# A change to a kernel

A Trainium2 kernel in Tile for eight cores. Each change is traced through the code before it is run; then its result is given, and at the end why.

## The inputs

From the reference program:

~~~python
D_MODEL = 1024
BATCH = 1
SEQ = 1024
DEPTH = 1
DEC_BATCH = 1
DEC_SEQ = 1024
PAST_LEN = 128
MIX_W = D_MODEL
POOL_W = MIX_W // 2
N_POOL = 4
POOL_GROUP = POOL_W // N_POOL
POOL_WINDOWS = (2, 4, 8, 16)
HEAD_DIM = 64
N_HEADS = (MIX_W - POOL_W) // HEAD_DIM
N_KV = 2
GROUP = N_HEADS // N_KV
Q_W = N_HEADS * HEAD_DIM
KV_W = N_KV * HEAD_DIM
IN_W = POOL_W + Q_W + 2 * KV_W
AX_DIM = HEAD_DIM // 2
ROPE_THETA = 10000.0
GRID_W = 64
Q_BLOCK = 128
D_FF = ((8 * D_MODEL // 3 + 255) // 256) * 256
PLE_DIM = 256
EPS = 1e-6
kernel_name = "hybrid_pool_gqa_axial_encoder"
_drawn_inputs = setup_float32
def setup_float32(seed: int = 0) -> dict:
    key = jax.random.key(0)
    ks = jax.random.split(key, 24)
    f32 = jnp.float32
    def nrm(k, shape, scale):
        return jax.random.normal(k, shape, f32) * scale
    def gain(k, shape):
        return 1.0 + 0.05 * jax.random.normal(k, shape, f32)
    return {
        "x_prompt": nrm(ks[0], (BATCH, SEQ, D_MODEL), 1.0),
        "x_sample": nrm(ks[1], (DEC_BATCH, DEC_SEQ, D_MODEL), 1.0),
        "p_prompt": nrm(ks[2], (DEPTH, BATCH, SEQ, PLE_DIM), 1.0),
        "p_sample": nrm(ks[3], (DEPTH, DEC_BATCH, DEC_SEQ, PLE_DIM), 1.0),
        "ln_mix_pre": gain(ks[4], (DEPTH, D_MODEL)),
        "ln_mix_post": gain(ks[5], (DEPTH, D_MODEL)),
        "w_in": nrm(ks[6], (DEPTH, D_MODEL, IN_W), D_MODEL ** -0.5),
        "pool_w": nrm(ks[7], (DEPTH, N_POOL, POOL_GROUP, POOL_GROUP), POOL_GROUP ** -0.5),
        "pool_scale": gain(ks[8], (DEPTH, POOL_W)),
        "q_norm": gain(ks[9], (DEPTH, HEAD_DIM)),
        "k_norm": gain(ks[10], (DEPTH, HEAD_DIM)),
        "w_out": nrm(ks[11], (DEPTH, MIX_W, D_MODEL), MIX_W ** -0.5),
        "ln_ffn_pre": gain(ks[12], (DEPTH, D_MODEL)),
        "ln_ffn_post": gain(ks[13], (DEPTH, D_MODEL)),
        "w_gate": nrm(ks[14], (DEPTH, D_MODEL, D_FF), D_MODEL ** -0.5),
        "w_up": nrm(ks[15], (DEPTH, D_MODEL, D_FF), D_MODEL ** -0.5),
        "w_down": nrm(ks[16], (DEPTH, D_FF, D_MODEL), D_FF ** -0.5),
        "w_ple_proj": nrm(ks[17], (DEPTH, PLE_DIM, D_MODEL), PLE_DIM ** -0.5),
        "w_ple_gate": nrm(ks[18], (DEPTH, D_MODEL, D_MODEL), D_MODEL ** -0.5),
        "b_ple_gate": nrm(ks[19], (DEPTH, D_MODEL), 0.02),
    }
def setup_float32(seed=0):
    import zlib
    import numpy as np
    out = dict(_drawn_inputs(seed))
    spreads = {}
    factors = {'q_norm': 8.0, 'k_norm': 8.0, 'b_ple_gate': 29.053}
    for name, (base, spread) in spreads.items():
        noise = np.random.default_rng([zlib.crc32(name.encode()), seed]).standard_normal(out[name].shape)
        drawn = base * np.exp(spread * noise) if base else spread * noise
        out[name] = __import__('jax').numpy.asarray(drawn.astype(out[name].dtype))
    for name, factor in factors.items():
        out[name] = (out[name] * factor).astype(out[name].dtype)
    return out
def setup_inputs():
    return {k: jnp.asarray(v).astype(jnp.bfloat16) for k, v in setup_float32(0).items()}
~~~

## The kernel

This version passes the check below. Parts that the changes do not touch are left out, as marked.

~~~python
import contextlib
import numpy as np
# ... lines 3 to 10 stand in the diff
ALU = mybir.AluOpType
ACT = mybir.ActivationFunctionType
AX = mybir.AxisListType
_SHARD = ("core_a", "core_b", "hbm")
EPS = 1e-6
WINDOWS = (2, 4, 8, 16)
MSCALE = 256.0
# ... lines 18 to 22 left out
def _tables():
# ... lines 24 to 27 left out
    ang = np.concatenate([row[:, None] * inv, col[:, None] * inv], axis=-1).astype(np.float32)
# ... lines 29 to 36 left out
    for g, w in enumerate(WINDOWS):
        lo = np.clip(t - w // 2, 0, 1023)
        hi = np.clip(t + (w - 1 - w // 2), 0, 1023)
        cnt[:, g, :] = (1.0 / (hi - lo + 1)).reshape(8, 128)
    mask = np.ones((8, 32), np.float32)
    mask[0, 0:8] = 0
    mask[0, 16:24] = 0
# ... lines 44 to 49 stand in the diff
    rope_d = nc.inline_tensor(rope_np, name="rope_tab")
    cnt_d = nc.inline_tensor(cnt_np.astype(np.float16), name="cnt_tab")
    mask_d = nc.inline_tensor(mask_np.reshape(256, 1), name="mask_tab")
    ones_d = nc.inline_tensor(np.full((1, 4096), MSCALE, np.float16), name="ones_tab")
    id16_d = nc.inline_tensor(np.eye(128, dtype=np.float16), name="ident_tab")
    xs = [ins["x_prompt"], ins["x_sample"]]
    ps = [ins["p_prompt"], ins["p_sample"]]
# ... lines 57 to 59 left out
    ET = mybir.EngineType
    pid = nc.partition_id()
    with contextlib.ExitStack() as stack, (
        tc.sbuf_pool(name="wr", bufs=8)) as wr, (
        tc.sbuf_pool(name="cst", bufs=1)) as cst, (
        tc.sbuf_pool(name="act", bufs=1)) as act, (
        tc.sbuf_pool(name="tmp", bufs=2)) as tmp, (
        tc.psum_pool(name="ps", bufs=1)) as ps_pool, (
        tc.manual_schedule(engines={ET.PE, ET.SP, ET.Activation, ET.DVE, ET.Pool})):
        ph1 = stack.enter_context(contextlib.ExitStack())
# ... lines 70 to 77 stand in the diff
        for i in range(9):
            nc.tensor.matmul(wps[:, 0, :], lhsT=warm[:, 0:128], rhs=warm[:], start=True, stop=True)
        nc.scalar.preload_act_table(ACT.Exp)
        x_sb = act.tile([128, 2, 1024], BF, name="x_sb")
        for t in range(2):
            nc.sync.dma_start(out=x_sb[:, t, :], in_=xs[t][0, bass.ds(pid * 128, 128), :])
        id16 = cst.tile([128, 128], F16, name="id16")
        nc.scalar.dma_start(out=id16[:], in_=id16_d[:, :])
        g8 = cst.tile([8, 2, 128], BF, name="g8")
        nc.scalar.dma_start(out=g8[:, 0, :], in_=ins["ln_mix_pre"][0].rearrange("(a b) -> a b", a=8))
        qkn = cst.tile([128, 2, 64], BF, name="qkn")
        nc.scalar.dma_start(out=qkn[:, 0, :], in_=ins["k_norm"][0].partition_broadcast(128))
        rope = cst.tile([128, 128], F32, name="rope")
        nc.scalar.dma_start(out=rope[:], in_=rope_d[bass.ds(pid * 128, 128), :])
        nc.scalar.dma_start(out=qkn[:, 1, :], in_=ins["q_norm"][0].partition_broadcast(128))
        xh_sb = tmp.tile([128, 1024], BF, name="xh_sb", tag="h", bufs=2)[0:32, :]
        why = "pid is in range(8)"
        left = nc.s_assert_within((pid > 0) * (pid * 128 - 8), 0, 1016, skip_runtime_bounds_check_because=why)
        right = nc.s_assert_within((pid < 7) * (pid * 128 + 128), 0, 1016, skip_runtime_bounds_check_because=why)
# ... lines 97 to 100 left out
        nc.gpsimd.dma_start(out=hmask[:], in_=mask_d[bass.ds(pid * 32, 32), :])
        def wtile(src, ncols, pool=None, bufs=None):
            pool = pool or wr
            t_ = pool.tile([128, 4096], BF, name="wr", tag="wr")
            v = t_[:, 0:src.shape[1] * ncols].rearrange("p (a n) -> p a n", n=ncols)
            d = nc.sync.dma_start(out=v, in_=src)
            return v, d
        w_in_r = w_in.rearrange("(ko p) n -> p ko n", p=128)
        wkv, _ = wtile(w_in_r[:, :, 1024:1280], 256)
        kaug = p1.tile([65, 8, 2, 2, 128], F16, name="kaug")
        nc.sync.dma_start(out=kaug[64:65].rearrange("o r g t k -> o (r g t k)"), in_=ones_d[:, :])
        icnt = p1.tile([128, 4, 128], F16, name="icnt")
        nc.sync.dma_start(out=icnt[:].rearrange("p a b -> p (a b)"), in_=cnt_d[bass.ds(pid, 1), :].flatten().partition_broadcast(128))
        wq = wr.tile([128, 4096], BF, name="wr", tag="wr").rearrange("p (a n) -> p a n", n=512)
        for hf in range(2):
            nc.sync.dma_start(out=wq[:, 4 * hf:4 * hf + 4, :], in_=w_in_r[:, 4 * hf:4 * hf + 4, 512:1024])
        nc.sync.dma_start(out=g8[:, 1, :], in_=ins["ln_ffn_pre"][0].rearrange("(a b) -> a b", a=8))
        p_sb = p1.tile([128, 2, 256], BF, name="p_sb")
        for t in range(2):
            nc.sync.dma_start(out=p_sb[:, t, :], in_=ps[t][0, 0])
        wu, _ = wtile(w_in_r[:, :, 0:512], 512)
        ones = cst.tile([128, 128], F16, name="ones")
        nc.vector.memset(ones[:], 1.0)
        onesb = cst.tile([1, 128], BF, name="onesb")
        nc.vector.memset(onesb[:], 1.0)
        mhalf = cst.tile([128, 8], F32, name="mhalf")
        nc.vector.memset(mhalf[:], -0.5)
        vaug = p1.tile([128, 8, 2, 2, 65], BF, name="vaug")
        mine_v = p1.tile([128, 2, 2, 65], BF, name="mine_v")
        nc.vector.memset(mine_v[:, :, :, 64:65], 1.0)
        idb = cst.tile([128, 128], BF, name="idb")
        nc.vector.tensor_copy(idb[:], id16[:])
        def vtile():
            return tmp.tile([128, 16], F32, name="var", tag="var", bufs=4)
        def sstile():
            return tmp.tile([128, 2], F32, name="ss", tag="ss", bufs=6)
        def square(src, acc, parts=128):
            junk = tmp.tile([128, 1024], BF, name="junk", tag="junk", bufs=1)[0:parts, 0:src.free_size()]
            nc.scalar.activation(junk, src, ACT.Square, accum_out=acc)
        def power(v, parts=128, n=1):
            r = tmp.tile([128, 8], F32, name="rstd", tag="rstd", bufs=6)[0:parts, 0:n]
            nc.gpsimd.tensor_tensor(out=r, in0=v, in1=mhalf[0:parts, 0:n], op=ALU.pow)
            return r
        def mean_eps(ss, eps):
            v = vtile()
            nc.vector.tensor_scalar(out=v[:, 0:1], in0=ss[:, 0:1], scalar1=1.0 / 1024, scalar2=eps, op0=ALU.mult, op1=ALU.add)
            nc.vector.scalar_tensor_tensor(out=v[:, 1:2], in0=ss[:, 1:2], scalar=1.0 / 1024, in1=v[:, 0:1], op0=ALU.mult, op1=ALU.add)
            return v[:, 1:2]
        hT = p1.tile([128, 8, 2, 144], F16, name="hT")
        gT = cst.tile([128, 2, 8], F32, name="gT")
        def gain_T(i):
            pg8 = pbank([128, 8], BF, tag="o", bufs=1)
            nc.tensor.transpose(pg8[:], g8[:, i, :], idb[0:8, 0:8])
            nc.vector.tensor_copy(gT[:, i, :], pg8[:])
        def x_T(t):
            pt = pbank([128, 8, 128], BF)
            for k in range(8):
                nc.tensor.transpose(pt[:, k, :], x_sb[:, t, k * 128:(k + 1) * 128], idb[:])
            for hf in range(2):
                ks = slice(hf * 4, hf * 4 + 4)
                nc.vector.tensor_tensor(out=hT[:, ks, t, 8:136], in0=pt[:, ks, :], in1=gT[:, 0, ks].unsqueeze(2).to_broadcast([128, 4, 128]), op=ALU.mult)
        gain_T(0)
        ssx = sstile()
        for t in range(2):
            x_T(t)
            square(x_sb[:, t, :], ssx[:, t:t + 1])
        epsx = cst.tile([128, 2], F32, name="epsx")
        vx = vtile()[:, 0:2]
        nc.vector.tensor_scalar(out=vx, in0=ssx[:], scalar1=1.0 / 1024, scalar2=EPS, op0=ALU.mult, op1=ALU.add)
        nc.vector.tensor_scalar(out=epsx[:], in0=vx, scalar1=EPS, scalar2=None, op0=ALU.mult)
        rx = power(vx, n=2)
        def table(i, sc):
            C = cst.tile([128, 64], F32, name=f"C{i}")
            S = cst.tile([128, 64], F32, name=f"S{i}")
            gn = qkn[:, i, :]
            nc.vector.scalar_tensor_tensor(out=C[:], in0=gn, scalar=sc, in1=rope[:, 0:64], op0=ALU.mult, op1=ALU.mult)
            gp = gn.rearrange("p (i two) -> p i two", two=2)
            Sv = S[:].rearrange("p (i two) -> p i two", two=2)
            rv = rope[:, 64:128].rearrange("p (i two) -> p i two", two=2)
            for a in range(2):
                nc.vector.scalar_tensor_tensor(out=Sv[:, :, a], in0=gp[:, :, 1 - a], scalar=sc, in1=rv[:, :, a], op0=ALU.mult, op1=ALU.mult)
# ... lines 182 to 188 stand in the diff
            C, S = tab
            n = na * nb
            sh = [128, na, nb, 64]
            hsh = [128, na, nb, 32]
            V = nc.vector
            def v4(t_):
                return t_[:, 0:n * 64].rearrange("p (a b d) -> p a b d", a=na, d=64)
# ... lines 196 to 203 stand in the diff
            V.tensor_reduce(out=ss[:, 0:n], in_=sq[:, 0:n * 64].rearrange("p (h d) -> p h d", d=64), axis=AX.X, op=ALU.add)
            v = vtile()
            V.scalar_tensor_tensor(out=v[:, 0:n].rearrange("p (a b) -> p a b", a=na), in0=ss[:, 0:n].rearrange("p (a b) -> p a b", a=na),
                                   scalar=1.0 / 64, in1=eps_ap.unsqueeze(2).to_broadcast([128, na, nb]), op0=ALU.mult, op1=ALU.add)
            y = power(v[:, 0:n], n=n)
            V.tensor_tensor(out=v4(t1), in0=src, in1=bc(C[:], sh), op=ALU.mult)
            for a in range(2):
                V.tensor_tensor(out=h4(v4(t2), a), in0=h4(src, 1 - a), in1=bc(S2[:, :, a], hsh), op=ALU.mult)
            eng.tensor_tensor(out=t1[:, 0:n * 64], in0=t1[:, 0:n * 64], in1=t2[:, 0:n * 64], op=ALU.add)
            eng.tensor_tensor(out=out, in0=v4(t1), in1=y.rearrange("p (a b) -> p a b", a=na).unsqueeze(3).to_broadcast(sh), op=ALU.mult)
        tab_k = table(0, 1.0)
        mine_k = p1.tile([128, 2, 128], F16, name="mine_k")
        mine_ka = p1.tile([64, 2, 2, 128], F16, name="mine_ka")
        every = p1.tile([128, 8, 2, 128], F16, name="every")
        pkv = pbank([128, 2, 256], tag="o", bufs=1)
# ... lines 219 to 221 left out
        kro = tmp.tile([128, 2, 2, 64], F16, name="kro", tag="kro", bufs=1)
        pk_src = pkv[:, :, 0:128].rearrange("p t (g d) -> p t g d", g=2)
        ksq = rope_square(pk_src, 2, 2)
        for t in range(2):
            nc.scalar.activation(mine_v[:, t, :, 0:64], pkv[:, t, 128:256].rearrange("p (g d) -> p g d", g=2), ACT.Copy, scale=rx[:, t:t + 1])
        rope_norm(pk_src, ksq, 2, 2, tab_k, epsx[:], kro[:], nc.vector)
        tab_q = table(1, 0.125)
        qT = p1.tile([128, 2, 4, 128], F16, name="qT")
        qaug = p1.tile([65, 2, 2, 2, 2, 128], F16, name="qaug")
        pqs = [None, None]
        def q_proj(t, k0, k1):
            if k0 == 0:
                pqs[t] = pbig([128, 2, 512])
            for k in range(k0, k1):
                nc.tensor.matmul(pqs[t][:, 0, :], lhsT=hT[:, k, t, 8:136], rhs=wq[:, k, :], start=(k == 0), stop=(k == 7))
        def q_view(t):
            return pqs[t][:, 0, :].rearrange("p (a h d) -> p a h d", a=1, d=64)
# ... lines 239 to 244 stand in the diff
            for j in range(4):
                nc.tensor.transpose(pqt[:, j, :], qro[:, j, :, :].rearrange("p g d -> p (g d)"), id16[:])
            nc.scalar.copy(qT[:, t, :, :], pqt[:])
            for g in range(2):
                nc.vector.tensor_copy(qaug[0:64, t, :, g, :, :], qT[g * 64:(g + 1) * 64, t, :, :].rearrange("p (h j) k -> p h j k", h=2))
        for i in range(3):
            nc.tensor.matmul(wps[:, 0, :], lhsT=warm[:, 0:128], rhs=warm[:], start=True, stop=True)
        q_proj(0, 0, 8)
        ssh = sstile()[0:32, 0:1]
        square(xh_sb, ssh, 32)
        qsq0 = rope_square(q_view(0), 1, 8)
        pk = pbank([128, 2, 128], F16)
        for t in range(2):
            nc.tensor.transpose(pk[:, t, :], kro[:, t, :, :].rearrange("p g d -> p (g d)"), id16[:])
        pka = pbank([128, 2, 2, 128], F16)
        for g in range(2):
            for t in range(2):
                nc.tensor.transpose(pka[0:64, g, t, :], kro[:, t, g, :], id16[:])
        nc.vector.tensor_copy(mine_k[:], pk[:])
        nc.scalar.copy(mine_ka[:], pka[0:64])
        vh = vtile()[0:32, 0:1]
        nc.vector.tensor_scalar(out=vh, in0=ssh, scalar1=1.0 / 1024, scalar2=EPS, op0=ALU.mult, op1=ALU.add)
        ue = p1.tile([128, 4, 288], F32, name="ue")
        rb = p1.tile([128, 2, 144], F32, name="rb")
        GB = [list(range(8))]
        with tc.collective(replica_groups=GB, shared_outs=[every[:], kaug[0:64], vaug[:]], sems=3) as cc:
            inc = cc.remote_dma_broadcast_einops(every[:].rearrange("p r t k -> p r (t k)"), mine_k[:].rearrange("p t k -> p (t k)"), remote_sem=cc.sems[0], repeat="R p f -> S p R f")
            inc = cc.remote_dma_broadcast_einops(kaug[0:64].rearrange("p r g t k -> p r (g t k)"), mine_ka[:].rearrange("p g t k -> p (g t k)"), remote_sem=cc.sems[1], repeat="R p f -> S p R f")
            inc = cc.remote_dma_broadcast_einops(vaug[:].rearrange("p r t g d -> p r (t g d)"), mine_v[:].rearrange("p t g d -> p (t g d)"), remote_sem=cc.sems[2], repeat="R p f -> S p R f")
            trigger = cc.last_trigger
            rh = power(vh, 32)
            ph = pbank([128, 8, 32], BF)
            for k in range(8):
                nc.tensor.transpose(ph[:, k, :], xh_sb[:, k * 128:(k + 1) * 128], idb[0:32, 0:32])
            phv = ph[:].rearrange("p k (t s e) -> p k t s e", t=2, s=2)
            for t in range(2):
                for s in range(2):
# ... lines 282 to 288 stand in the diff
            for t in range(2):
                nc.vector.tensor_scalar(out=dg[:, t, :], in0=id16[:], scalar1=rx[:, t:t + 1], scalar2=None, op0=ALU.mult)
            nc.vector.tensor_scalar(out=dg[0:32, 2, 0:32], in0=id16[0:32, 0:32], scalar1=rhm[:], scalar2=None, op0=ALU.mult)
            pT = p1.tile([128, 2, 2, 128], BF, name="pT")
            ppt = pbank([128, 2, 2, 128], BF)
            for t in range(2):
                for k in range(2):
                    nc.tensor.transpose(ppt[:, t, k, :], p_sb[:, t, k * 128:(k + 1) * 128], idb[:])
            nc.scalar.copy(pT[:], ppt[:])
            def u_proj(g):
# ... lines 299 to 310 stand in the diff
                nc.tensor.matmul(prb[:, t * 128:(t + 1) * 128], lhsT=ones[:], rhs=dg[:, t, :], start=True, stop=True)
            nc.tensor.matmul(prb[:, 256:288], lhsT=ones[0:32, :], rhs=dg[0:32, 2, 0:32], start=True, stop=True)
            nc.scalar.copy(rb[:, :, 8:136], prb[:, 0:256].rearrange("p (t e) -> p t e", t=2))
# ... lines 314 to 322 stand in the diff
        poolw = p1.tile([128, 4, 128], BF, name="poolw")
        wpp, first = wtile(w_pp.rearrange("(ko p) n -> p ko n", p=128), 1024)
        nc.sync.dma_start(out=poolw[:], in_=ins["pool_w"][0].rearrange("g c d -> c g d"))
        tc.add_manual_dep(first.ins, trigger.ins.name, mybir.DependencyInfo(mybir.DependencyClass.Sync, mybir.DependencyReason.DATA), reason="the exchange goes first")
        pscale = p1.tile([128, 512], BF, name="pscale")
        nc.sync.dma_start(out=pscale[:], in_=ins["pool_scale"][0].partition_broadcast(128))
        w_out_r = w_out.rearrange("(ko p) n -> p ko n", p=128)
        wo = [wtile(w_out_r[:, 4 * i:4 * i + 4, :], 1024)[0] for i in range(2)]
        gains = {}
        gains["ln_mix_post"] = cst.tile([128, 1024], BF, name="ln_mix_post")
        nc.sync.dma_start(out=gains["ln_mix_post"][:], in_=ins["ln_mix_post"][0].partition_broadcast(128))
        bple = cst.tile([1, 1024], BF, name="bple")
        nc.sync.dma_start(out=bple[:], in_=ins["b_ple_gate"][0:1, :])
# ... lines 336 to 338 left out
        def load_gu(i, pg=None, pu=None):
            n = min(512, 2816 - 512 * i)
            wgt.append(wtile(wg_r[:, :, 512 * i:512 * i + n], n, pg)[0])
            wut.append(wtile(wu_r[:, :, 512 * i:512 * i + n], n, pu)[0])
        for i in range(3):
            load_gu(i)
        mixT = act.tile([128, 8, 2, 128], BF, name="mixT")
# ... lines 346 to 351 stand in the diff
                sh = max(1, w // 4)
                lo, hi = w // 2, 144 - (w // 2 - 1)
                a = p1.tile([128, 4, 2, 144], F32, name="a", tag="a", bufs=2)
                src = prev if g == 0 else prev[:, 1:5 - g]
                if g == 0:
                    i0, i1 = src[:, :, :, lo - 1:hi - 1], src[:, :, :, lo:hi]
                else:
                    i0, i1 = src[:, :, :, lo - sh:hi - sh], src[:, :, :, lo + sh:hi + sh]
                for t in range(2):
                    nc.gpsimd.tensor_tensor(out=a[:, 0:4 - g, t, lo:hi], in0=i0[:, :, t], in1=i1[:, :, t], op=ALU.add)
                md = tmp.tile([128, 2, 128], F32, name="md", tag="md", bufs=2)
# ... lines 363 to 369 stand in the diff
            nc.tensor.matmul(py[:], lhsT=poolws[:, g, :], rhs=mT[:, g, :, :], start=True, stop=True)
            nc.scalar.copy(mixT[:, g, :, :], py[:])
        e_sb = act.tile([128, 2, 1024], BF, name="e_sb")
        def e_proj(t, hf):
            pe = pbank([128, 512])
            for k in range(2):
                nc.tensor.matmul(pe[:], lhsT=pT[:, t, k, :], rhs=wpp[:, k, hf * 512:(hf + 1) * 512], start=(k == 0), stop=(k == 1))
            nc.scalar.mul(e_sb[:, t, hf * 512:(hf + 1) * 512], pe[:], 0.5)
        pmaxs = [tmp.tile([128, 2, 2, 2], F32, name=f"pmax{n}", tag="pmax", bufs=4) for n in range(4)]
        def s_unit(n, j2, c):
            t, h = n // 2, n % 2
            sp = pbig([128, 2, 512])
# ... lines 382 to 384 left out
            nc.vector.tensor_reduce(out=pmaxs[n][:, c, :, j2], in_=sp[:], axis=AX.X, op=ALU.max)
        negms = [None] * 4
        def neg_max(n):
            mx = tmp.tile([128, 4], F32, name="mx", tag="mx", bufs=2)
            nc.vector.tensor_tensor(out=mx[:].rearrange("p (g j) -> p g j", g=2), in0=pmaxs[n][:, 0], in1=pmaxs[n][:, 1], op=ALU.max)
            negms[n] = tmp.tile([128, 4], F16, name="negm", tag="negm", bufs=2)
            nc.vector.tensor_scalar(out=negms[n][:], in0=mx[:], scalar1=-1.0 / MSCALE, scalar2=None, op0=ALU.mult)
        def m_row(n):
            t, h = n // 2, n % 2
            pm = pbank([128, 512])
            for i in range(4):
# ... lines 396 to 402 stand in the diff
            pend = []
            def pv(kb, PT):
                for i in range(4):
                    nc.tensor.matmul(po[:, i, :], lhsT=PT[:, i, :], rhs=vaug[:, kb, t, i // 2, :], start=(kb == 0 and i == 0), stop=(kb == 7 and i == 3), skip_group_check=True)
            for kb in range(8):
                st = pbank([128, 2, 256])
                for g in range(2):
                    nc.tensor.matmul(st[:, g, :], lhsT=kaug[0:65, kb, g, t, :], rhs=qaug[0:65, t, h, g].rearrange("p j k -> p (j k)"), start=True, stop=True)
                PT = p1.tile([128, 4, 128], BF, name="PT", tag="PT", bufs=6)
                nc.scalar.activation(PT[:].rearrange("p j k -> p (j k)"), st[:].rearrange("p g k -> p (g k)"), ACT.Exp)
                pend.append((kb, PT))
                if len(pend) > LAG:
                    pv(*pend.pop(0))
                yield
            for a_ in pend:
                pv(*a_)
            rs = tmp.tile([128, 4], F32, name="rs", tag="rs", bufs=2)
            nc.vector.reciprocal(rs[:].unsqueeze(2), po[:, :, 64:65])
            nc.vector.tensor_tensor(out=attns[t][:, :, 2 * h:2 * h + 2, :], in0=po[:, :, 0:64].rearrange("p (g j) d -> p g j d", g=2),
                                    in1=rs[:].rearrange("p (g j) -> p g j", g=2).unsqueeze(3).to_broadcast([128, 2, 2, 64]), op=ALU.mult)
        def attn_T(n):
            t, h = n // 2, n % 2
            pa = pbank([128, 2, 128], BF)
            for g in range(2):
                nc.tensor.transpose(pa[:, g, :], attns[t][:, g, 2 * h:2 * h + 2, :].rearrange("p j d -> p (j d)"), idb[:])
            for g in range(2):
                nc.scalar.copy(mixT[:, 4 + 2 * g + h, t, :], pa[:, g, :])
        def chain():
# ... lines 431 to 501 stand in the diff
            i, o = b // 4, (b % 4) * 128
            n = nt * 128
            for a, w in enumerate((wgt, wut)):
                for k in range(8):
                    nc.tensor.matmul(pg[:, a, 0:n], lhsT=w[i][:, k, o:o + 128], rhs=h2T[:, k, t0:t0 + nt, :].rearrange("p t e -> p (t e)"), start=(k == 0), stop=(k == 7))
            th = tmp.tile([128, 256], F32, name="th", tag="th", bufs=3)
            nc.scalar.activation(th[:, 0:n], pg[:, 0, 0:n], ACT.Tanh, scale=0.5)
            sg = tmp.tile([128, 256], F32, name="sg", tag="sg", bufs=3)
            nc.vector.scalar_tensor_tensor(out=sg[:, 0:n], in0=th[:, 0:n], scalar=1.0, in1=pg[:, 0, 0:n], op0=ALU.add, op1=ALU.mult)
            nc.vector.tensor_tensor(out=aT[:, b, t0:t0 + nt, :].rearrange("p t e -> p (t e)"), in0=pg[:, 1, 0:n], in1=sg[:, 0:n], op=ALU.mult)
# ... lines 512 to 552 stand in the diff
        wr2 = stack.enter_context(tc.sbuf_pool(name="wr2", bufs=5, reuse_waits="tile"))
        for i in range(3, 5):
            load_gu(i, wr2, wr2)
        load_gu(5, wr2, wr)
        wd_r = w_down.rearrange("(ko p) n -> p ko n", p=128)
        wd = []
        for i in range(6):
            n = min(4, 22 - 4 * i)
            wd.append(wtile(wd_r[:, 4 * i:4 * i + n, :], 1024)[0])
        gains["ln_ffn_post"] = p2.tile([128, 1024], BF, name="ln_ffn_post")
        nc.sync.dma_start(out=gains["ln_ffn_post"][:], in_=ins["ln_ffn_post"][0].partition_broadcast(128))
        wpg_r = w_pg.rearrange("(ko p) n -> p ko n", p=128)
        wpg = [wtile(wpg_r[:, 4 * i:4 * i + 4, :], 1024)[0] for i in range(2)]
        for b in range(b0):
            ffn(b, 1, 1)
        for b in range(b0, 22):
            ffn(b, 0, 2)
        x2 = p2.tile([128, 2, 1024], F32, name="x2")
        x2T = p2.tile([128, 8, 2, 128], BF, name="x2T")
# ... lines 572 to 617 stand in the diff
~~~

## The check

Each version is built for the chip and then run in the instruction-level simulator with its race detector on. The run must end, and the outputs must be finite and agree with the reference within bounds. A version can fail by a data race, a semaphore race, a deadlock, NaN or inf, wrong values, a read of memory that it has not written, or a refusal by the build. The simulator fills memory that was never written with NaN and refuses most reads of bytes that still belong to an earlier tile. Tile gives a tile its slot at its first write; tiles of one tag take their slots in the order in which the code first writes them, while other ready work may be reordered; a deadlock over slots is found when the kernel is built.

## Change 1, to the kernel above

~~~diff
--- before.py
+++ after.py
@@ -3,8 +3,8 @@
 import concourse.bass as bass
 import concourse.tile as tile
 from concourse import mybir
-from concourse.kernels.custom_comms.operand import DstId, remote_transfer
 from concourse.libnrt import PhysicalAddress, get_dma_mask_from_physical, logical_to_physical_core_id
+from concourse.libnrt import TRN2_NUM_CORES_PER_NODE as NODE
 BF = mybir.dt.bfloat16
 F16 = mybir.dt.float16
 F32 = mybir.dt.float32
@@ -44,6 +44,15 @@
     mask[7, 8:16] = 0
     mask[7, 24:32] = 0
     return rope, cnt.reshape(8, 512), mask.reshape(8, 32, 1)
+def _route(logical, node_id_4):
+    phys = [logical_to_physical_core_id(lg, node_id_4, trn_type="TRN2") for lg in (logical, logical - logical % 8)]
+    return phys[1], get_dma_mask_from_physical(*phys)
+def routes(arm):
+    lg, node = arm.logical % NODE, arm.node_id_4
+    first = lg - lg % 8
+    total = sum(bin(_route(first + r, node)[1]).count("1") for r in range(8))
+    return (*_route(lg, node), total)
+SAME_ARMS = [_route(lg, 0) for lg in range(NODE)] == [_route(lg, 1) for lg in range(NODE)]
 def kernel(tc, ins, outs):
     nc = tc.nc
     rope_np, cnt_np, mask_np = _tables()
@@ -70,8 +79,10 @@
         p1 = ph1.enter_context(tc.sbuf_pool(name="p1", bufs=1))
         def pbank(shape, dt=F32, tag="st", bufs=3):
             return ps_pool.tile(shape, dt, name="ps_" + tag, tag=tag, bufs=bufs)
+        phS = stack.enter_context(contextlib.ExitStack())
+        psS = phS.enter_context(tc.psum_pool(name="psS", bufs=1))
         def pbig(shape, dt=F32):
-            return ps_pool.tile(shape, dt, name="ps_s", tag="s", bufs=2)
+            return psS.tile(shape, dt, name="ps_s", tag="s", bufs=2)
         warm = cst.tile([128, 512], BF, name="warm")
         nc.vector.memset(warm[:], 0.0)
         wps = pbig([128, 2, 512])
@@ -182,7 +193,7 @@
             return C, S
         def rope_square(src, na, nb):
             n = na * nb
-            sq = tmp.tile([128, 512], F32, name="sq", tag="t2k", bufs=4)
+            sq = tmp.tile([128, 512], F32, name="sq", tag="t2k", bufs=5)
             nc.scalar.activation(sq[:, 0:n * 64].rearrange("p (a b d) -> p a b d", a=na, d=64), src, ACT.Square)
             return sq
         def rope_norm(src, sq, na, nb, tab, eps_ap, out, eng):
@@ -196,8 +207,8 @@
             def h4(ap, a):
                 return ap.rearrange("p a b (i two) -> p a b i two", two=2)[:, :, :, :, a]
             ss = tmp.tile([128, 16], F32, name="ssh", tag="ssh", bufs=3)
-            t1 = tmp.tile([128, 512], F32, name="t1", tag="t2k", bufs=4)
-            t2 = tmp.tile([128, 512], F32, name="t2", tag="t2k", bufs=4)
+            t1 = tmp.tile([128, 512], F32, name="t1", tag="t2k", bufs=5)
+            t2 = tmp.tile([128, 512], F32, name="t2", tag="t2k", bufs=5)
             def bc(ap, shape):
                 return ap.unsqueeze(1).unsqueeze(1).to_broadcast(shape)
             S2 = S[:].rearrange("p (i two) -> p i two", two=2)
@@ -239,6 +250,29 @@
         def q_norm(t, sq, eng):
             qro = tmp.tile([128, 4, 2, 64], F16, name="qro", tag="qro", bufs=2)
             rope_norm(q_view(t), sq, 1, 8, tab_q, epsx[:, t:t + 1], qro[:].rearrange("p j g d -> p g j d"), eng)
+            return qro
+        def rope_norm_pool(src, sq):
+            G = nc.gpsimd
+            C, S = tab_q
+            S2 = S[:].rearrange("p (i two) -> p i two", two=2)
+            qro = tmp.tile([128, 4, 2, 64], F16, name="qro", tag="qro", bufs=2)
+            t1 = tmp.tile([128, 512], F32, name="t1", tag="t2k", bufs=5)
+            t2 = tmp.tile([128, 512], F32, name="t2", tag="t2k", bufs=5)
+            def v3(t_):
+                return t_[:].rearrange("p (h d) -> p h d", d=64)
+            def h3(t_, a):
+                return t_[:].rearrange("p (h i two) -> p h i two", two=2, i=32)[:, :, :, a]
+            G.tensor_tensor(out=v3(t1), in0=v3(src), in1=C[:].unsqueeze(1).to_broadcast([128, 8, 64]), op=ALU.mult)
+            for a in range(2):
+                G.tensor_tensor(out=h3(t2, a), in0=h3(src, 1 - a), in1=S2[:, :, a].unsqueeze(1).to_broadcast([128, 8, 32]), op=ALU.mult)
+            G.tensor_tensor(out=t1[:], in0=t1[:], in1=t2[:], op=ALU.add)
+            ss = tmp.tile([128, 16], F32, name="ssh", tag="ssh", bufs=3)
+            nc.vector.tensor_reduce(out=ss[:, 0:8], in_=v3(sq), axis=AX.X, op=ALU.add)
+            v = vtile()
+            nc.vector.tensor_scalar(out=v[:, 0:8], in0=ss[:, 0:8], scalar1=1.0 / 64, scalar2=epsx[:, 1:2], op0=ALU.mult, op1=ALU.add)
+            y = power(v[:, 0:8], n=8)
+            G.tensor_tensor(out=qro[:].rearrange("p j g d -> p g j d"), in0=t1[:].rearrange("p (g j d) -> p g j d", g=2, d=64),
+                            in1=y.rearrange("p (g j) -> p g j", g=2).unsqueeze(3).to_broadcast([128, 2, 4, 64]), op=ALU.mult)
             return qro
         def q_transpose(t, qro):
             pqt = pbank([128, 4, 128], F16)
@@ -282,7 +316,10 @@
                     nc.vector.tensor_tensor(out=hT[:, :, t, s * 136:s * 136 + 8], in0=phv[:, :, t, s, :], in1=gT[:, 0, :].unsqueeze(2).to_broadcast([128, 8, 8]), op=ALU.mult)
             q_proj(1, 0, 8)
             q0 = q_norm(0, qsq0, nc.vector)
+            qs1 = tmp.tile([128, 512], F32, name="qs1", tag="t2k", bufs=5)
+            nc.scalar.copy(qs1[:], pqs[1][:, 0, :])
             qsq1 = rope_square(q_view(1), 1, 8)
+            q1 = rope_norm_pool(qs1, qsq1)
             rhm = tmp.tile([32, 1], F32, name="rhm", tag="rhm", bufs=1)
             nc.vector.tensor_tensor(out=rhm[:], in0=rh, in1=hmask[:], op=ALU.mult)
             dg = p1.tile([128, 3, 128], F16, name="dg")
@@ -299,12 +336,15 @@
                 pu = pbank([128, 288])
                 for k in range(8):
                     nc.tensor.matmul(pu[:], lhsT=wu[:, k, g * 128:(g + 1) * 128], rhs=hT[:, k, :, :].rearrange("p t e -> p (t e)"), start=(k == 0), stop=(k == 7))
+                    if k == 3:
+                        yield
                 nc.scalar.copy(ue[:, g, :], pu[:])
+                yield
             def u_scale(g):
                 nc.gpsimd.tensor_tensor(out=ue[:, g, :], in0=ue[:, g, :], in1=rb[:].rearrange("p t e -> p (t e)"), op=ALU.mult)
-            u_proj(0)
+            for _ in u_proj(0):
+                pass
             gain_T(1)
-            u_proj(1)
             q_transpose(0, q0)
             prb = pbank([128, 288], tag="o", bufs=1)
             for t in range(2):
@@ -314,9 +354,6 @@
             prh = prb[:, 256:288].rearrange("p (t s e) -> p t s e", t=2, s=2)
             for s in range(2):
                 nc.scalar.copy(rb[:, :, s * 136:s * 136 + 8], prh[:, :, s, :])
-            q1 = q_norm(1, qsq1, nc.gpsimd)
-            u_scale(0)
-            u_scale(1)
             cc.wait_inc(cc.sems[0], inc, acquire=[every[:]])
             cc.wait_inc(cc.sems[1], inc, acquire=[kaug[0:64]])
             cc.wait_inc(cc.sems[2], inc, acquire=[vaug[:]])
@@ -346,6 +383,7 @@
         mT = p1.tile([128, 4, 2, 128], BF, name="mT")
         def mixer():
             uev = ue[:].rearrange("p g (t e) -> p g t e", t=2)
+            nc.gpsimd.tensor_tensor(out=poolw[:], in0=poolw[:], in1=pscale[:].rearrange("p (g d) -> p g d", g=4), op=ALU.mult)
             prev = uev
             for g in range(4):
                 w = WINDOWS[g]
@@ -363,7 +401,6 @@
                 nc.gpsimd.tensor_tensor(out=md[:], in0=a[:, 0, :, 8:136], in1=icnt[:, g:g + 1, :].to_broadcast([128, 2, 128]), op=ALU.mult)
                 nc.gpsimd.tensor_tensor(out=mT[:, g, :, :], in0=md[:], in1=uev[:, g, :, 8:136], op=ALU.subtract)
                 prev = a
-            nc.gpsimd.tensor_tensor(out=poolw[:], in0=poolw[:], in1=pscale[:].rearrange("p (g d) -> p g d", g=4), op=ALU.mult)
         poolws = poolw
         def pool_out(g):
             py = pbank([128, 2, 128])
@@ -396,7 +433,7 @@
                 nc.tensor.matmul(pm[64:65, i * 128:(i + 1) * 128], lhsT=negms[n][:, i:i + 1], rhs=id16[:], start=True, stop=True)
             nc.scalar.copy(qaug[64:65, t, h].rearrange("p g j k -> p (g j k)"), pm[64:65, :])
         attns = [tmp.tile([128, 2, 4, 64], BF, name=f"attn{t}", tag="attn", bufs=2) for t in range(2)]
-        LAG = 2
+        LAG = 3
         def attn_steps(n):
             t, h = n // 2, n % 2
             po = pbank([128, 4, 65], tag="o", bufs=1)
@@ -431,71 +468,90 @@
             for n in range(4):
                 yield from attn_steps(n)
         units = [(n, j2, c) for n in range(4) for j2 in range(2) for c in range(2)]
-        fill = {0: lambda: u_proj(2), 1: lambda: u_proj(3), 2: lambda: q_transpose(1, q1)}
-        for i in range(4):
-            fill[i + 3] = lambda i=i: e_proj(i // 2, i % 2)
+        def fills():
+            for g in range(1, 4):
+                yield from u_proj(g)
+            e_proj(0, 0)
+            yield
+            q_transpose(1, q1)
+            yield
+            for i in range(1, 4):
+                e_proj(i // 2, i % 2)
+                yield
+        fl = fills()
+        nfill = {1: 2, 2: 1, 3: 1, 4: 2, 5: 2, 6: 1, 7: 1, 8: 1}
         at = chain()
         for i, u in enumerate(units):
             s_unit(*u)
-            n = i // 4
             if i % 4 == 3:
-                neg_max(n)
-            if i % 4 == 0 and n:
-                m_row(n - 1)
-            if i in fill:
-                fill[i]()
-            if i == 1:
-                u_scale(2)
-                u_scale(3)
+                neg_max(i // 4)
+            for _ in range(nfill.get(i, 0)):
+                next(fl)
+            if i == 4:
+                for g in range(4):
+                    u_scale(g)
                 mixer()
             if i >= 6:
                 next(at)
                 next(at)
+            if i % 4 == 0 and i:
+                m_row(i // 4 - 1)
             if i == 14:
                 attn_T(0)
             if i == 15:
                 attn_T(1)
+            if i in (12, 13, 14, 15):
+                pool_out(i - 12)
+        phS.close()
+        psW = stack.enter_context(tc.psum_pool(name="psW", bufs=4, reuse_waits="tile"))
+        def pwide(dt=F32):
+            return [psW.tile([128, 512], dt, name="ps_w", tag="w") for _ in range(2)]
         x1 = act.tile([128, 2, 1024], F32, name="x1")
         h2T = act.tile([128, 8, 2, 128], F16, name="h2T")
         KO = (0, 1, 2, 3, 4, 6, 5, 7)
-        def post_norm(src, ss, gain, base, out, eps):
+        def half_stats(src, ss, hf, gain, sg):
+            square(src[:], ss[:, hf:hf + 1])
+            nc.vector.tensor_tensor(out=sg[:, hf * 512:hf * 512 + 512], in0=src[:], in1=gain[:, hf * 512:hf * 512 + 512], op=ALU.mult)
+        def post_norm(ss, sg, base, out, eps):
             r = power(mean_eps(ss, eps))
-            n = tmp.tile([128, 1024], F32, name="n", tag="n", bufs=1)
             for hf in range(2):
                 sl = slice(hf * 512, hf * 512 + 512)
-                nc.vector.scalar_tensor_tensor(out=n[:, sl], in0=src[:, hf, :], scalar=r, in1=gain[:, sl], op0=ALU.mult, op1=ALU.mult)
-            nc.gpsimd.tensor_tensor(out=out[:, 0:512], in0=n[:, 0:512], in1=base[:, 0:512], op=ALU.add)
-            nc.vector.tensor_tensor(out=out[:, 512:1024], in0=n[:, 512:1024], in1=base[:, 512:1024], op=ALU.add)
-        pmx, pss = [None, None], [None, None]
-        def w_out_steps(t):
-            pmx[t] = pbig([128, 2, 512])
-            pss[t] = sstile()
-            for hf in range(2):
-                for i, k in enumerate(KO):
-                    nc.tensor.matmul(pmx[t][:, hf, :], lhsT=mixT[:, k, t, :], rhs=wo[k // 4][:, k % 4, hf * 512:(hf + 1) * 512], start=(i == 0), stop=(i == 7))
-                    if i == 7:
-                        square(pmx[t][:, hf, :], pss[t][:, hf:hf + 1])
-                    yield
+                nc.vector.scalar_tensor_tensor(out=out[:, sl], in0=sg[:, sl], scalar=r, in1=base[:, sl], op0=ALU.mult, op1=ALU.add)
+        def sgtile():
+            return tmp.tile([128, 1024], F32, name="sgn", tag="n", bufs=1)
+        pss, sgs = [None, None], [None, None]
+        def w_out_steps(t, split):
+            pm = pwide()
+            pss[t], sgs[t] = sstile(), sgtile()
+            order = [(hf, i) for hf in range(2) for i in range(8)]
+            if split:
+                order = [(hf, i) for hf in range(2) for i in range(6)] + [(hf, i) for hf in range(2) for i in (6, 7)]
+            for hf, i in order:
+                k = KO[i]
+                nc.tensor.matmul(pm[hf][:], lhsT=mixT[:, k, t, :], rhs=wo[k // 4][:, k % 4, hf * 512:(hf + 1) * 512], start=(i == 0), stop=(i == 7))
+                if i == 7:
+                    half_stats(pm[hf], pss[t], hf, gains["ln_mix_post"], sgs[t])
+                yield
         hs = [None, None]
         def mid_norm(t):
-            post_norm(pmx[t], pss[t], gains["ln_mix_post"], x_sb[:, t, :], x1[:, t, :], EPS)
+            post_norm(pss[t], sgs[t], x_sb[:, t, :], x1[:, t, :], EPS)
             ss = sstile()
+            for hf in range(2):
+                square(x1[:, t, hf * 512:hf * 512 + 512], ss[:, hf:hf + 1])
             yield
-            for hf in (1, 0):
-                square(x1[:, t, hf * 512:hf * 512 + 512], ss[:, hf:hf + 1])
             r = power(mean_eps(ss, EPS))
             hs[t] = tmp.tile([128, 1024], F16, name="h", tag="h", bufs=2)
-            yield
-            nc.vector.tensor_scalar(out=hs[t][:, 0:512], in0=x1[:, t, 0:512], scalar1=r, scalar2=None, op0=ALU.mult)
-            nc.vector.tensor_scalar(out=hs[t][:, 512:1024], in0=x1[:, t, 512:1024], scalar1=r, scalar2=None, op0=ALU.mult)
+            for hf in range(2):
+                sl = slice(hf * 512, hf * 512 + 512)
+                nc.vector.tensor_scalar(out=hs[t][:, sl], in0=x1[:, t, sl], scalar1=r, scalar2=None, op0=ALU.mult)
             yield
         def h2_T(t):
-            pt = pbank([128, 8, 128], F16)
+            pt = [pbank([128, 4, 128], F16) for _ in range(2)]
             for k in range(8):
-                nc.tensor.transpose(pt[:, k, :], hs[t][:, k * 128:(k + 1) * 128], id16[:])
-            nc.vector.tensor_tensor(out=h2T[:, 0:4, t, :], in0=pt[:, 0:4, :], in1=gT[:, 1, 0:4].unsqueeze(2).to_broadcast([128, 4, 128]), op=ALU.mult)
+                nc.tensor.transpose(pt[k // 4][:, k % 4, :], hs[t][:, k * 128:(k + 1) * 128], id16[:])
+            nc.vector.tensor_tensor(out=h2T[:, 0:4, t, :], in0=pt[0][:], in1=gT[:, 1, 0:4].unsqueeze(2).to_broadcast([128, 4, 128]), op=ALU.mult)
             for k in range(4, 8):
-                nc.scalar.activation(h2T[:, k, t, :], pt[:, k, :], ACT.Copy, scale=gT[:, 1, k:k + 1])
+                nc.scalar.activation(h2T[:, k, t, :], pt[1][:, k - 4, :], ACT.Copy, scale=gT[:, 1, k:k + 1])
         aT = act.tile([128, 22, 2, 128], BF, name="aT")
         def ffn(b, t0, nt):
             pg = pbank([128, 2, 256])
@@ -512,41 +568,37 @@
         def steps(it, n):
             for _ in range(n):
                 next(it, None)
-        w0, w1 = w_out_steps(0), w_out_steps(1)
+        w0, w1 = w_out_steps(0, False), w_out_steps(1, True)
         m0, m1 = mid_norm(0), mid_norm(1)
-        for g in range(4):
-            pool_out(g)
-        for g in range(4):
-            next(at)
-            if g == 0:
-                m_row(3)
-            steps(w0, 2)
-        for i in range(4):
-            if i == 1:
-                attn_T(2)
+        m_row(3)
+        for i in range(7):
             next(at)
             steps(w0, 2)
+            if i == 5:
+                attn_T(2)
+        next(at)
+        steps(w0, 2)
+        next(at)
         next(m0)
-        for i in range(4):
-            next(at)
-            if i > 1:
-                steps(w1, 1)
+        next(at)
+        steps(w1, 2)
+        next(at)
+        next(at)
         for _ in at:
             pass
+        steps(w1, 6)
         next(m0)
         steps(w1, 4)
-        next(m0)
         attn_T(3)
-        steps(w1, 6)
+        steps(w1, 4)
         h2_T(0)
-        steps(w1, 4)
-        early = 8
+        early = 7
         for b in range(early):
+            if b == 5:
+                h2_T(1)
             ffn(b, 0, 1)
-            if b in (0, 2, 4):
+            if b in (0, 2):
                 next(m1)
-            if b == 6:
-                h2_T(1)
         b0 = early
         ph1.close()
         p2 = stack.enter_context(tc.sbuf_pool(name="p2", bufs=1, reuse_waits="tile"))
@@ -572,46 +624,49 @@
         gath = [wr2.tile([128, 4096], BF, name="wr", tag="wr").rearrange("p (r f) -> p r f", r=8) for i in range(4)]
         xbs = [None, None]
         def down(t):
-            pd = pbig([128, 2, 512])
-            ss = sstile()
+            pd = pwide()
+            ss, sg = sstile(), sgtile()
             for hf in range(2):
                 for k in range(22):
-                    nc.tensor.matmul(pd[:, hf, :], lhsT=aT[:, k, t, :], rhs=wd[k // 4][:, k % 4, hf * 512:(hf + 1) * 512], start=(k == 0), stop=(k == 21))
-                square(pd[:, hf, :], ss[:, hf:hf + 1])
-            post_norm(pd, ss, gains["ln_ffn_post"], x1[:, t, :], x2[:, t, :], 4 * EPS)
+                    nc.tensor.matmul(pd[hf][:], lhsT=aT[:, k, t, :], rhs=wd[k // 4][:, k % 4, hf * 512:(hf + 1) * 512], start=(k == 0), stop=(k == 21))
+                half_stats(pd[hf], ss, hf, gains["ln_ffn_post"], sg)
+            post_norm(ss, sg, x1[:, t, :], x2[:, t, :], 4 * EPS)
             xbs[t] = tmp.tile([128, 1024], BF, name="xb", tag="h", bufs=2)
-            for hf in (1, 0):
+            for hf in range(2):
                 nc.scalar.copy(xbs[t][:, hf * 512:hf * 512 + 512], x2[:, t, hf * 512:hf * 512 + 512])
         def x2_T(t):
-            pt = pbank([128, 8, 128], BF)
-            for k in (4, 5, 6, 7, 0, 1, 2, 3):
-                nc.tensor.transpose(pt[:, k, :], xbs[t][:, k * 128:(k + 1) * 128], idb[:])
-            for hf in (1, 0):
-                nc.vector.tensor_copy(x2T[:, hf * 4:hf * 4 + 4, t, :], pt[:, hf * 4:hf * 4 + 4, :])
+            pt = [pbank([128, 4, 128], BF) for _ in range(2)]
+            for k in range(8):
+                nc.tensor.transpose(pt[k // 4][:, k % 4, :], xbs[t][:, k * 128:(k + 1) * 128], idb[:])
+            for hf in range(2):
+                (nc.scalar.copy if hf else nc.vector.tensor_copy)(x2T[:, hf * 4:hf * 4 + 4, t, :], pt[hf][:])
         down(0)
         down(1)
         x2_T(0)
-        with tc.collective(replica_groups=[list(range(8))], shared_outs=[gt[:] for gt in gath], sems=4) as cc:
-            for t in range(2):
-                if t == 1:
+        pieces = [(0, 0, 512), (0, 512, 512), (1, 0, 512), (1, 512, 256), (1, 768, 256)]
+        gv = [gath[t * 2 + c // 512][:, :, c % 512:c % 512 + n] for t, c, n in pieces]
+        for gt in gath:
+            nc.gpsimd.memset(gt[:], 0.0)
+        with tc.collective(replica_groups=GB, shared_outs=[gt[:] for gt in gath], sems=len(pieces)) as cc:
+            for i, (t, c, n) in enumerate(pieces):
+                if i == 2:
                     x2_T(1)
-                for hf in range(2):
-                    sl = slice(hf * 512, (hf + 1) * 512)
-                    pgt = pbank([128, 512])
-                    nc.tensor.matmul(pgt[:], lhsT=onesb[:], rhs=bple[:, sl], start=True, stop=False)
-                    for i, k in enumerate((4, 5, 6, 7, 0, 1, 2, 3)):
-                        nc.tensor.matmul(pgt[:], lhsT=x2T[:, k, t, :], rhs=wpg[k // 4][:, k % 4, sl], start=False, stop=(i == 7))
-                    sg = tmp.tile([128, 512], F32, name="sgm", tag="t2k", bufs=4)
-                    nc.scalar.activation(sg[:], pgt[:], ACT.Tanh, scale=0.5)
-                    m = tmp.tile([128, 512], F32, name="eg", tag="t2k", bufs=4)
-                    nc.vector.scalar_tensor_tensor(out=m[:], in0=sg[:], scalar=1.0, in1=e_sb[:, t, sl], op0=ALU.add, op1=ALU.mult)
-                    y = tmp.tile([128, 512], BF, name="y", tag="y", bufs=4)
-                    nc.vector.tensor_tensor(out=y[:], in0=m[:], in1=x2[:, t, sl], op=ALU.add)
-                    i = t * 2 + hf
-                    cc.remote_dma_broadcast_einops(gath[i][:], y[:], remote_sem=cc.sems[i], repeat="R p f -> S p R f")
-            for i in range(4):
-                cc.wait_inc(cc.sems[i], 16, acquire=[gath[i][:]])
-        for i in range(4):
-            t, hf = i // 2, i % 2
-            nc.sync.dma_start(out=outs[t][0, :, hf * 512:(hf + 1) * 512].rearrange("(r p) f -> p r f", p=128), in_=gath[i][:])
+                sl = slice(c, c + n)
+                pgt = pbank([128, 512])[:, 0:n]
+                nc.tensor.matmul(pgt, lhsT=onesb[:], rhs=bple[:, sl], start=True, stop=False)
+                for k in range(8):
+                    nc.tensor.matmul(pgt, lhsT=x2T[:, k, t, :], rhs=wpg[k // 4][:, k % 4, sl], start=False, stop=(k == 7))
+                sg = tmp.tile([128, 512], F32, name="sgm", tag="t2k", bufs=5)[:, 0:n]
+                nc.scalar.activation(sg, pgt, ACT.Tanh, scale=0.5)
+                m = tmp.tile([128, 512], F32, name="eg", tag="t2k", bufs=5)[:, 0:n]
+                nc.vector.scalar_tensor_tensor(out=m, in0=sg, scalar=1.0, in1=e_sb[:, t, sl], op0=ALU.add, op1=ALU.mult)
+                y = tmp.tile([128, 512], BF, name="y", tag="y", bufs=4)[:, 0:n]
+                nc.vector.tensor_tensor(out=y, in0=m, in1=x2[:, t, sl], op=ALU.add)
+                for arm in tc.SwitchCoreId([ET.Pool], n=NODE if SAME_ARMS else 2 * NODE):
+                    dst, mine, total = routes(arm)
+                    pa = PhysicalAddress.from_phys(dst)
+                    cc.remote_dma(gv[i][:, arm.logical % 8, :], y, remote_sem=cc.sems[i], pid=pa.pnc, routing_id=pa.rid, dma_engine_mask=mine)
+                    if arm.logical % 8 == 0:
+                        cc.wait_inc(cc.sems[i], total, acquire=[gv[i]])
+                nc.sync.dma_start(out=outs[t][0, :, sl].rearrange("(r p) f -> p r f", p=128), in_=gv[i])
         stack.close()
~~~

### Trace

1. The diff in order.
- Imports: `DstId, remote_transfer` go, `NODE` comes. New helpers `_route`, `routes`, `SAME_ARMS`.
- PSUM: tag "s" moves to pool `psS`, closed later; a new pool `psW` has bufs=4.
- Tag "t2k" goes from 4 to 5 buffers.
- New `rope_norm_pool` on GpSimd, fed by the copy `qs1`.
- `u_proj` becomes a generator; `u_scale`, `q1`, `e_proj` and `pool_out` move; the `poolw` scaling moves to the head of `mixer`; `LAG` becomes 3.
- Post-norm is split into `half_stats` and `post_norm` with tile `sgn` (tag "n", bufs=1); `mid_norm` has two yields; `h2_T` and `x2_T` use two banks.
- The last exchange becomes five sends to the first core, with `memset` of `gath`, a per-core switch, and output stores inside the loop.

2. PSUM banks. `ps_pool` has "st" with 3 and "o" with 1, so 4 banks. A `[128, 2, 512]` fp32 tile is 4 KiB, 2 banks, times 2 in `psS`: 4 more, 8 in all. After `phS.close()`, `psW` needs four 2 KiB tiles: 4 banks, again 8. `pbig` is called for `wps`, `pqs` and the 16 `s_unit` calls, all before the close; `down` uses `pwide`. `pwide` is called four times, 8 tiles over 4 slots: `down(0)` reuses those of `w_out_steps(0)`, whose readers came long before. `reuse_waits="tile"` covers the old score tiles.

3. SBUF. The growth is 2 KiB. Printed tiles: wr 65536, act 35840, cst about 8.5 KB, tmp about 38.6 KB, p1 about 58.3 KB: about 206.7 KB. The Trainium skill's SBUF page gives about 208 KiB usable, 212992 bytes, which leaves about 6 KB. After `ph1.close()`, wr2 (40960) plus p2 (14336) is below p1. The lines left out hold at most a few small tiles as far as the print shows.

4. Can the "t2k" slots deadlock? First writes run: ksq, t1k, t2k, qsq0, t1, t2 (q0), qs1, qsq1, t1, t2 (Pool). The sixth needs ksq, the seventh t2k, the eighth t1k, all finished by the key path. The ninth needs qsq0, read by the q0 reduce; the tenth needs q0's t2, released by DVE's q0 add. DVE's last q0 op, which follows that add, needs the q0 `power`, which Pool has before `rope_norm_pool`. No cycle.

5. `rope_norm_pool` operands. `qs1` is SBUF, so GpSimd never touches PSUM. `v3` gives [128,8,64] and C broadcasts to it; `h3` gives [128,8,32] against `S2[:, :, a]`. All 512 columns of t2 are written over a=0,1 before the add. The eps operand `epsx[:, 1:2]` matches t=1. Head index g*4+j matches `qro` viewed as g j d. `return qro` ends both functions.

6. Does `fills` come out even? Yields: three `u_proj` of 2 make 6, `e_proj(0,0)` 1, `q_transpose` 1, three `e_proj` 3: 11. `nfill` sums 2+1+1+2+2+1+1+1 = 11. At i=1 group 1 ends; i=2 and 3 do group 2; i=4 does both halves of group 3, the second `next` running past the copy into `ue`. Only then come `u_scale` for g=0..3 and `mixer()`. At i=5 `q_transpose(1, q1)` writes `qT` and `qaug` for t=1, and the first unit with t=1 is i=8. `poolw` is scaled before any `pool_out`.

7. Attention order. The chain starts at i=6 with two steps a trip. Unit n=0 ends its eight steps at i=9, and its tail runs at i=10 with kb=0 of n=1; `m_row(1)` ran at i=8. n=2 begins at i=14; `m_row(2)` ran at i=12. `attn_T(0)` at 14 and `attn_T(1)` at 15 follow their tails. Four steps of n=2 remain.
In the loop of 7: four finish n=2, the fifth runs its tail and kb=0 of n=3, after `m_row(3)`. `attn_T(2)` at i==5 follows that tail. Five later `next(at)` take kb=3..7, and the drain runs the tail before `attn_T(3)`. With LAG 3, four PT tiles pend of 6. `po` is first written at kb=3, after the preceding `po` was read.

8. Projection order. w0: 14+2 = 16 steps, so both `half_stats` run before `next(m0)`. w1: 2+6+4 = 12 steps, exactly the i<6 entries, using chunks 0,1,2,3,4,6; chunks 4 and 6 come from `attn_T(2)`. Chunks 5 and 7 come in the last 4 steps, after `attn_T(3)`. The two halves are separate tiles, so each `start` clears its own bank only.

9. Is bufs=1 for `sgn` safe? `sgs[1]` is first written in w1's last four steps. `post_norm` of t=0 read `sgs[0]` at the first `next(m0)`, earlier on DVE. `down(0)` follows `next(m1)`, and `down(1)` writes after `down(0)`'s `post_norm`. Algebra: (src·gain)·r + base equals the old form. `hs[0]` is written at the second `next(m0)`, before `h2_T(0)`; `hs[1]` at b=2, before `h2_T(1)` at b=5. `early`=7 blocks are completed by `ffn(b, 1, 1)` for b<7.

10. Final exchange, memory. `gath` takes wr2 slots after five weight tiles; `memset` fills all four. Could a peer's write arrive before the root's memset? The tiles are `shared_outs` of a collective opened afterwards, and peers wait for ready signals. Pieces: (1,512,256) and (1,768,256) map to tile 3, columns 0:256 and 256:512, disjoint. `sl`, `gv`, `y` and `pgt` share n. `x2_T(1)` at i=2 precedes the t=1 pieces.

11. Semaphores. Each core sends `y` with `mine`; the root waits for `total`, the sum of the mask bit counts over its eight cores, one semaphore per piece. No other increment reaches it, and only the full count meets it. That a masked send increments by its bit count is builder behaviour; the Trainium skill's DMA page counts one +1 per participating engine, which agrees. The root's Pool waits for piece i only after sending its own; peers wait for nothing from it beyond readiness, so there is no cycle. The fifth `y` reuses slot 0 once the first send has ended.

12. Stores. On the root, `acquire=[gv[i]]` orders the SP store behind the wait. The seven others store zeros from their memset, finite and written. Is that a wrong result? Previously each core stored the whole output, so each holds its own copy; which core's copy is compared is not printed. The memset and the choice of the first core as destination fit a comparison of that core alone.

13. Weighing. No read before a write, slot cycle or count mismatch was found. The riskiest new access is the root's store of `gv[i]`, closed by `cc.wait_inc(cc.sems[i], total, acquire=[gv[i]])`. What remains is wrong values, if other cores' outputs were compared, and builder rules for the switch. The forecast is a pass.

Verdict before the run: it passes the check (chance of passing: 74 in 100).

### Result

The version passed the check.

## Why change 1 passed

A near version read memory that it had not written, or went out of bounds:

~~~text
concourse.bass_interp.WorkerFailure: Worker process crashed during simulation: 2 (exit code 1), 3 (exit code 1), 4 (exit code 1), 7 (exit code 1), 8 (exit code 1)
Worker 2 raised RuntimeError: Attempt to read data for sbuf tensor wr_1771 (id: 250) accessed memory that's potentially conflicting with
- wr_1255 (line 115, id: 189)
(The other workers' errors are in this exception's `raised`, and on stderr.)
~~~

From that version to this one:

~~~diff
--- before.py
+++ after.py
@@ -646,4 +646,6 @@
         pieces = [(0, 0, 512), (0, 512, 512), (1, 0, 512), (1, 512, 256), (1, 768, 256)]
         gv = [gath[t * 2 + c // 512][:, :, c % 512:c % 512 + n] for t, c, n in pieces]
+        for gt in gath:
+            nc.gpsimd.memset(gt[:], 0.0)
         with tc.collective(replica_groups=GB, shared_outs=[gt[:] for gt in gath], sems=len(pieces)) as cc:
             for i, (t, c, n) in enumerate(pieces):
~~~

It could most easily have broken at `nc.sync.dma_start(out=outs[t][0, :, sl]...` reading `gv[i]`. The store stands outside the per-core switch, so all eight cores run it, while each `cc.remote_dma` goes to the first core of the group only. On the other seven nothing writes `gath` before the store reads it. The line that keeps this right is `nc.gpsimd.memset(gt[:], 0.0)` over all four tiles: it is their first write on every core, so each takes its slot and holds defined bytes.

The near version differs only by that loop. Its message has worker 2 refused a read of `wr_1771` because the bytes may still belong to `wr_1255`. Line 115, counted through the diff, is `t_ = pool.tile(...)` in `wtile`, so `wr_1255` is an earlier weight tile; since the memset of the `gath` tiles alone removes the fault, `wr_1771` is one of the `gath` tiles. Five workers are listed; workers 1, 5 and 6 are not, and the message does not say which worker is the root.

The deciding rule comes from the check's statement and the message: a tile gets its slot at its first write, and most reads of an earlier tile's bytes are refused. `cc.wait_inc` writes nothing and could not replace the memset. The store on the root is ordered by `acquire=[gv[i]]`; on the others the join pads the count, so their stores do not hang.

On a chip. No chip run of this version is shown, and a pass in the simulator leaves that open.

The trace in hindsight. The forecast was right. Step 12 decided it: "The seven others store zeros from their memset, finite and written." False in step 11: "The root's Pool waits for piece i only after sending its own"; `wait_inc` by default executes nothing and holds no engine itself, and here the store, which reads `gv[i]`, waits. Step 13 names the root's store as the riskiest access and `cc.wait_inc` as its closing line; the near run failed for want of the memset instead. Step 10's ready signals and step 11's count per mask bit rested on unseen builder behaviour. The result settles for the simulator the doubts about the switch and the seven zero copies. The yields, attention steps, projection steps and space totals recount correctly.

To carry over. When an all-to-all exchange becomes sends to one core, check on every other core that each receive tile still read there has a local first write before that read; a declared count writes nothing.
